# A change to a kernel

A Trainium2 kernel in raw Bass. Each change is traced through the code before it is run; then its result is given, and at the end why.

## The inputs

From the reference program:

~~~python
D_MODEL = 1024
BATCH = 1
SEQ = 512
DEPTH = 2
GRID_W = 64
CTX_LEN = 256
N_MIXERS = 2
N_ATTN_LAYERS = (DEPTH + N_MIXERS - 1) // N_MIXERS
N_RET_LAYERS = DEPTH // N_MIXERS
HEAD_DIM = 64
N_HEADS = D_MODEL // HEAD_DIM
N_KV_HEADS = N_HEADS // 4
GQA_GROUP = N_HEADS // N_KV_HEADS
WINDOW = 128
ATTN_BLOCK = 128
ATTN_PROJ = (N_HEADS + 2 * N_KV_HEADS) * HEAD_DIM
RET_HEADS = D_MODEL // 256
RET_QK_DIM = D_MODEL // RET_HEADS
RET_V_DIM = 2 * D_MODEL // RET_HEADS
RET_VWIDTH = 2 * D_MODEL
RET_CHUNK = 128
RET_PROJ = 2 * D_MODEL + 2 * RET_VWIDTH
D_FF = -(-8 * D_MODEL // (3 * 256)) * 256
ROPE_BASE = 10000.0
EPS = 1e-6
NEG_INF = -1e30
HY_WIDTH = D_MODEL // 4
HY_GROUPS = 4
ATT_WIDTH = D_MODEL // 2
ATT_HEADS = 4
ATT_HEAD_DIM = ATT_WIDTH // (2 * ATT_HEADS)
POOL_WINDOWS = (2, 4, 8, 16)
POOL_WIDTH = D_MODEL - HY_WIDTH - ATT_WIDTH
POOL_GROUP = POOL_WIDTH // len(POOL_WINDOWS)
IN_WIDTH = 3 * HY_WIDTH + 3 * ATT_WIDTH + POOL_WIDTH
ROPE_THETA = 500000.0
def setup_inputs(seed=0):
    out = dict(first_inputs(seed))
    for name, value in second_inputs(seed + 1).items():
        if name != "x":
            out[name + "_2"] = value
    return out
def setup_inputs(seed=0):
    import zlib
    import numpy as np
    out = dict(_drawn_inputs(seed))
    spreads = {}
    factors = {'norm1_g': 4.291,
     'norm2_g': 4.164,
     'attn_q_norm': 8.0,
     'attn_k_norm': 8.0,
     'attn_sink': 8.0,
     'ret_gn_g': 6.874,
     'hy_conv_b_2': 3.981,
     'hy_fb1_2': 5.807,
     'hy_freq1_2': 5.002,
     'hy_fb2_2': 4.341,
     'hy_freq2_2': 5.056,
     'att_lq1_2': 8.0,
     'att_lk1_2': 4.78,
     'att_lk2_2': 9.41,
     'att_subln_g_2': 3.531,
     'pool_b_2': 7.455,
     'pool_scale_2': 3.926,
     'moe_bgc_2': 5.582,
     'moe_bgf_2': 28.236,
     'ple_bg_2': 27.55,
     'att_lq2_2': 3.278}
    for name, (base, spread) in spreads.items():
        noise = np.random.default_rng([zlib.crc32(name.encode()), seed]).standard_normal(out[name].shape)
        drawn = base * np.exp(spread * noise) if base else spread * noise
        out[name] = jnp.asarray(drawn.astype(out[name].dtype))
    for name, factor in factors.items():
        out[name] = (out[name] * factor).astype(out[name].dtype)
    return out
~~~

## The kernel

This version passes the check below. Parts that the changes do not touch are left out, as marked.

~~~python
import math
from contextlib import ExitStack
import numpy as np
import concourse.bass as bass
from concourse import mybir
from concourse.alu_op_type import AluOpType as ALU
F32 = mybir.dt.float32
F32R = mybir.dt.float32r
ACT = mybir.ActivationFunctionType
AX = mybir.AxisListType
P = 128
D = 1024
S = 512
L = 256
# ... lines 15 to 26 left out
NB = 13056
# ... lines 28 to 36 left out
for _n, _w in (("cc", 16), ("ada_b", 96), ("n1", 16), ("n2", 16), ("qn", 1), ("kn", 1), ("sink", 16), ("dl", 8),
# ... lines 38 to 58 left out
    def then_inc(self, sem, by):
        return self
# ... lines 61 to 64 left out
    def wait_ge(self, sem, value):
        if self.met.get(sem.name, 0) < value:
            self.met[sem.name] = value
            if self.e is not None:
                self.e.wait_ge(sem, value)
    def matmul(self, o, w, x, first, last):
        return NOTHING if self.e is None else self.e.matmul(o, w, x, start=first, stop=last)
    def transpose(self, o, x, ident):
        return NOTHING if self.e is None else self.e.transpose(o, x, ident)
    def activation(self, *a, **k):
        return NOTHING if self.e is None else self.e.activation(*a, **k)
    def tensor_copy(self, *a):
        return NOTHING if self.e is None else self.e.tensor_copy(*a)
    def tensor_tensor(self, *a):
        return NOTHING if self.e is None else self.e.tensor_tensor(*a)
# ... lines 80 to 100 left out
        return 0 if self.e is None else self.e.value_load(x, min_val=low, max_val=high)
# ... lines 102 to 106 left out
    def done(self, *events, by=1):
        self.n += by
        for event in events:
            self.table[event] = self.n
        return self.sem, by
    def mark(self, event):
        self.table[event] = self.n
    def at(self, event):
        return self.sem, self.value(event)
    def value(self, event):
        return self.table[event] if self.sure else self.table.get(event, 0)
    def now(self):
        return self.sem, self.n
class Ring:
    def __init__(self, aps):
        self.aps, self.n, self.place, self.back, self.before = aps, 0, {}, {}, ()
# ... lines 123 to 128 left out
    def of(self, name):
        return self.aps[self.place.get(name, 0) % len(self.aps)]
# ... lines 131 to 133 left out
    def give(self, name, *counts):
        self.back[self.place.get(name, -1)] = counts
    def behind(self, name, q):
        return self.back.get(self.place[name] + 1 + q - len(self.aps), ())
def build(nc, io, out):
    ctx = ExitStack()
    with ctx:
# ... lines 141 to 152 left out
        BF = sb("BF", [P, NB])
# ... lines 154 to 157 left out
        IDT = sb("IDT", [P, P])
        MEAN = {n: sb(f"MEAN{n}", [P, P]) for n in (128, 512, 1024)}
        BD64 = sb("BD64", [P, P])
        SM = sb("SM", [P, 1100])
# ... lines 162 to 166 left out
        HD = nc.dram_tensor("placed_in", (NBLK * P, D), F32, kind="Internal").ap()
        OD = nc.dram_tensor("placed_out", (NBLK * P, D), F32, kind="Internal").ap()
# ... lines 169 to 181 left out
        XP = [(0, 0, S), (1, S, L)]
        XO = XP[:1]
        pe_done, act_done, dve_done, pool_done = (signal("s_" + n) for n in ("pe", "act", "dve", "pool"))
# ... lines 185 to 188 left out
        ada_in = [signal(f"l_a{z}") for z in range(12)]
        bank = ring([PS[:, i, :] for i in range(8)])
        small = [0]
        def sm(n):
# ... lines 193 to 195 left out
            return SM[:, a:a + n]
        def scr(i, n=512):
            return SCR[:, i, 0:n]
        def pc(name, a=0, n=1):
            c = PCOLS[name][0] + a
            return PRM[:, c:c + n]
        EPS6, EPS5, ONE = sm(1), sm(1), sm(1)
        class Weights:
            def __init__(self):
                n = len(UNITS)
                self.raw_aps = [RAW[:, i, :] for i in range(2)] + [BF[:, 6824 + 1024 * i:7848 + 1024 * i] for i in range(3)]
# ... lines 207 to 262 left out
        def hi_upto(act, event):
            while W.high < W.open["act"]:
# ... lines 265 to 274 left out
                act.activation(hi, W.raw_aps[W.raw[u]], ACT.Copy).then_inc(*act_done.done(("hi", u)))
# ... lines 276 to 305 left out
        def act_constants(act, name, place, at, event):
            src = io[name]
            act.dma_start(BF[:, at:at + src.shape[1]], src).then_inc(*const_in[place].done(event, by=16))
        def take_bank(pe, name, n=512):
            o = bank.take(name)[:, 0:n]
            for count in bank.empty(name):
                pe.wait_ge(*count)
            return o
        def pe_project(pe, key, kt, parts, x, ready=None):
            outs = [take_bank(pe, key + (j,), n) for j, _, n in parts]
# ... lines 316 to 331 left out
        def pe_outputs(pe, key, kt, parts, x, ready, order=None):
            order = order or range(kt)
            outs = [[take_bank(pe, key + (m, j), n) for j, _, n in parts] for m in range(2)]
# ... lines 335 to 361 left out
        def pe_tokens(pe, key, tl, us):
            j, c = (0, tl * P) if tl < 4 else (1, (tl - 4) * P)
            o = take_bank(pe, key)
# ... lines 365 to 386 left out
        def pe_mean(pe, s, j, n):
            o = take_bank(pe, ("mean", s, j), n)
# ... lines 389 to 402 left out
            dve.wait_ge(*dve_done.now())
        def dve_norm(dve, s, k, j, n, A, B, *counts):
            h = h_ring.take(("h", s, k, j))[:, 0:n]
            for count in (*h_ring.empty(("h", s, k, j)), *counts):
                dve.wait_ge(*count)
            r = sq_ring.of(("rr", s, j))[:, 0:n]
            dve.scalar_tensor_tensor(h, XS[j][:, k, :], A[:, k:k + 1], r, ALU.mult, ALU.mult).then_inc(
                *dve_done.done(("h", s, k, j)))
            if k == 7:
                sq_ring.give(("rr", s, j), dve_done.now())
        def dve_norm_lo(dve, s, k, j, n, B):
            if k % 2:
                return
            h = h_ring.of(("h", s, k, j))[:, 0:n]
            dve.wait_ge(*dve_done.at(("h", s, k, j)))
            dve.wait_ge(*act_done.at(("hi", s, k, j)))
            dve.scalar_tensor_tensor(HS[j].lo[:, k, :], h, B[:, k:k + 1], HS[j].hf[:, k, :], ALU.add, ALU.subtract).then_inc(
                *dve_done.done(("lo", s, k, j)))
            h_ring.give(("h", s, k, j), dve_done.now())
        def act_norm(act, s, k, j, n, B):
            h = h_ring.of(("h", s, k, j))[:, 0:n]
            act.wait_ge(*dve_done.at(("h", s, k, j)))
            act.activation(HS[j].hi[:, k, :], h, ACT.Identity, bias=B[:, k:k + 1]).then_inc(*act_done.done(("hi", s, k, j)))
            if k % 2:
                act.wait_ge(*act_done.now())
                act.activation(h, h, ACT.Identity, bias=B[:, k:k + 1]).then_inc(*act_done.done(("hb", s, k, j)))
        def pool_norm(pool, s, k, j, n):
            if k % 2 == 0:
                return
            h = h_ring.of(("h", s, k, j))[:, 0:n]
            pool.wait_ge(*act_done.at(("hb", s, k, j)))
            pool.tensor_tensor(HS[j].lo[:, k, :], h, HS[j].hf[:, k, :], ALU.subtract).then_inc(
                *pool_done.done(("lo", s, k, j)))
            h_ring.give(("h", s, k, j), pool_done.now())
        def free_h(eng, s):
            eng.wait_ge(*pe_done.at(("h used", s)))
        def rms_pe(pe, s, parts):
            for j, _, n in parts:
                pe_mean(pe, s, j, n)
        def rms_act(act, s, parts, B, before):
            for j, _, n in parts:
                act_root(act, s, j, n, EPS6)
            free_h(act, before)
            for j, _, n in parts:
                for k in range(8):
                    act_norm(act, s, k, j, n, B[:, 8 * j:8 * j + 8])
        def rms_dve(dve, s, parts, A, B, before):
            for j, _, n in parts:
                dve_root(dve, s, j, n)
            free_h(dve, before)
            for j, _, n in parts:
                for k in range(8):
                    dve_norm(dve, s, k, j, n, A[:, 8 * j:8 * j + 8], B[:, 8 * j:8 * j + 8])
                    dve_norm_lo(dve, s, k, j, n, B[:, 8 * j:8 * j + 8])
        def rms_pool(pool, s, parts, before):
            free_h(pool, before)
            for j, _, n in parts:
                for k in range(8):
                    pool_norm(pool, s, k, j, n)
        def dve_residual(dve, s, m, parts, gate, before):
            for j, _, n in parts:
                dve.wait_ge(*pe_done.at((s, "out", m, j)))
                if before is not None:
                    dve.wait_ge(*dve_done.at(("x", before, j, m)))
                x = XS[j][:, m, :]
                dve.scalar_tensor_tensor(x, bank.of((s, "out", m, j))[:, 0:n], gate(j, m), x, ALU.mult, ALU.add).then_inc(
                    *dve_done.done(("x", s, j, m)))
                bank.give((s, "out", m, j), dve_done.now())
        RING = [BF[:, i * 1024:i * 1024 + 1024] for i in range(12)]
# ... lines 472 to 477 stand in the diff
        def sp_ada(sp):
            load_unit(sp, 0)
            load_unit(sp, 1)
            for m in range(48):
                if m >= 12:
                    sp.wait_ge(*pe_done.at(("ada", m - 12)))
                sp.dma_start(RING[m % 12], io["ada0"][m]).then_inc(*ada_in[m % 12].done(("ada", m), by=16))
                if m in (16, 20, 24):
                    load_unit(sp, 2 + (m - 16) // 4)
        def sp_ada1(sp, m):
            sp.wait_ge(*(dve_done.at(("ada1", m - 6)) if m >= 6 else dve_done.at("attention over")))
            sp.dma_start(RING1[m % 6], io["ada1"][m]).then_inc(*ada_in[m % 6].done(("ada1", m), by=16))
        def pe_ada(pe):
# ... lines 491 to 508 stand in the diff
            act.dma_start(XF[:, :], io["xt"]).then_inc(*x_in.done("x", by=16))
            act.wait_ge(*prm_in.at("all"))
            act.wait_ge(*dve_done.at("constants"))
            act.activation(cact, pc("cc", 0, 16), ACT.Silu).then_inc(*act_done.done("cact"))
            act.activation(IDR[:, :], IDT[:, :], ACT.Copy).then_inc(*act_done.done("idr"))
            for k in range(8):
# ... lines 515 to 529 stand in the diff
            A, B = AB[i][q // 3]
            dve.scalar_tensor_tensor(A[:, 8 * j:8 * j + 8], mods[i][:, j, 8 * (q + 1):8 * (q + 2)], 1.0,
                                     pc("n2" if q else "n1", 8 * i, 8), ALU.add, ALU.mult).then_inc(*dve_done.done())
            dve.tensor_copy(B[:, 8 * j:8 * j + 8], mods[i][:, j, 8 * q:8 * q + 8]).then_inc(*dve_done.done(("AB", i, q)))
        def dve_ada(dve):
            dve.memset(EPS6, 1e-6).then_inc(*dve_done.done())
            dve.memset(EPS5, 1e-5).then_inc(*dve_done.done())
            dve.memset(ONE, 1.0).then_inc(*dve_done.done())
            for n in MEAN:
                dve.memset(MEAN[n][:, :], 1.0 / n).then_inc(*dve_done.done())
            dve.memset(BD64[:, :], 0.0).then_inc(*dve_done.done())
            dve.wait_ge(*dve_done.now())
            dve.memset(BD64[0:64, 0:64], 1.0 / 64).then_inc(*dve_done.done())
            dve.memset(BD64[64:128, 64:128], 1.0 / 64).then_inc(*dve_done.done("constants"))
            dve.wait_ge(*prm_in.at("all"))
            for k in range(8):
# ... lines 546 to 559 stand in the diff
            dve.wait_ge(*dve_done.now())
# ... lines 561 to 571 stand in the diff
            dve_scales(dve, 0, 3, 1)
        def dve_ada1(dve, m):
            dve.wait_ge(*const_in["c_f"].at("crow"))
            dve.wait_ge(*act_done.at("crow"))
            dve.wait_ge(*ada_in[m % 6].at(("ada1", m)))
            for j in range(2 if m < 16 else 1):
                if m:
                    dve.wait_ge(*dve_done.at(("ada1", m - 1, min(j, 1 if m < 17 else 0))))
                dve.tensor_tensor_reduce(DUMP[j], RING1[m % 6], CROW[:, j, :], 1.0, 0.0, ALU.mult, ALU.add,
                                         mods[1][:, j, m:m + 1]).then_inc(*dve_done.done(("ada1", m), ("ada1", m, j)))
            if m == 47:
                dve.wait_ge(*dve_done.now())
                for j, n in ((0, 48), (1, 16)):
                    dve.tensor_tensor(mods[1][:, j, 0:n], mods[1][:, j, 0:n], pc("ada_b", 48, n), ALU.add).then_inc(
                        *dve_done.done())
                dve.wait_ge(*dve_done.now())
                dve_scales(dve, 1, 0, 0)
                dve_scales(dve, 1, 0, 1)
                dve_scales(dve, 1, 3, 0)
        def pool_ada(pool):
            lo_upto(pool, "pool", "start")
            for j, _, n in XP:
                for k in range(8):
                    pool_norm(pool, "att", k, j, n)
        COS, SIN = BF[:, 0:512], BF[:, 512:1024]
        MSK = BF[:, 1024:1280].rearrange("p (a b) -> p a b", a=2)
        kD = BF[:, 1280:4352].rearrange("p (a t) -> p a t", a=4)
        vD = BF[:, 4352:5888].rearrange("p (a g d) -> p a g d", a=6, g=4)
        qT = [BF[:, 5888 + 1536 * i:7424 + 1536 * i].rearrange("p (a t) -> p a t", a=2) for i in range(2)]
        PR = ring([BF[:, 8960 + 640 * i:9600 + 640 * i] for i in range(6)])
        OP = [Pair(12288, 4, S), Pair(16384, 4, L)]
        nsink = sm(16)
        mx, nm, ss, es, rs = sm(8), sm(8), sm(8), sm(8), sm(8)
        def hn(i, role, j):
            a = 2304 * (i % 2) + 768 * ("sq", "q1", "rr").index(role)
            flat = SCR[:, :, :].rearrange("p a b -> p (a b)")
            return flat[:, a:a + S] if j == 0 else flat[:, a + S:a + T_ALL]
        HEADS = [("k", m) for m in range(2)] + [("q", 2 * g + m) for g in range(4) for m in range(2)]
        def head_dst(key, j):
            what, m = key
            if what == "k":
                return hn(m, "q1", j)
            c0, n = ((0, S), (S, L))[j]
            return qT[m // 2 % 2][:, m % 2, c0:c0 + n]
        def pe_head(pe, key):
            pe_project(pe, key, 8, XP, h_pair, h_ready("att"))
        def pe_head_mean(pe, key):
            i = HEADS.index(key)
            for j, _, n in XP:
                o = take_bank(pe, ("hm", key, j), n)
                pe.wait_ge(*act_done.at(("hsq", key, j)))
                pe.matmul(o, BD64[:, :], hn(i, "sq", j), True, True).then_inc(*pe_done.done(("hm", key, j)))
        def act_head(act, key):
            i = HEADS.index(key)
            for j, _, n in XP:
                hi_upto(act, key + (j,))
                act.wait_ge(*pe_done.at(key + (j,)))
                if i >= 2:
                    act.wait_ge(*(pool_done if j == 0 else dve_done).at(("head", HEADS[i - 2], j)))
                act.activation(hn(i, "sq", j), bank.of(key + (j,))[:, 0:n], ACT.Square).then_inc(
                    *act_done.done(("hsq", key, j)))
        def act_head_root(act, key):
            i = HEADS.index(key)
            for j, _, n in XP:
                act.wait_ge(*pe_done.at(("hm", key, j)))
                act.activation(hn(i, "rr", j), bank.of(("hm", key, j))[:, 0:n], ACT.Sqrt, bias=EPS6).then_inc(
                    *act_done.done(("hrr", key, j)))
                bank.give(("hm", key, j), act_done.now())
        def act_keys(act, m):
            for j, c0, n in XP:
                act.wait_ge(*(pool_done if j == 0 else dve_done).at(("head", ("k", m), j)))
                for g in range(2):
                    for h2 in range(2):
                        act.activation(kD[64 * h2:64 * h2 + 64, 2 * m + g, c0:c0 + n],
                                       hn(m, "q1", j)[64 * g:64 * g + 64, :], ACT.Copy).then_inc(*act_done.done())
            act_done.mark(("keys", m))
        def dve_head(dve, key):
            i = HEADS.index(key)
            for j, _, n in XP:
# ... lines 651 to 656 left out
                dve.tensor_scalar(hn(i, "q1", j), bank.of(key + (j,))[:, 0:n], pc("kn" if key[0] == "k" else "qn"), None,
                                  ALU.mult).then_inc(*dve_done.done(("hq1", key, j)))
                bank.give(key + (j,), dve_done.now())
        def dve_head_root(dve, key):
            i = HEADS.index(key)
            for j, _, n in XP:
# ... lines 663 to 714 left out
        def pe_values(pe, g, blk):
# ... lines 716 to 727 left out
            for jt in range(len(keys)):
# ... lines 729 to 733 left out
                for hh in range(4):
                    pe.wait_ge(*pool_done.at(("p", g, 4 * blk + hh)))
                    t = pe.transpose(tb[:, hh * P:(hh + 1) * P], PR.of(("p", g, 4 * blk + hh))[:, jt * P:(jt + 1) * P],
                                     IDT[:, :])
# ... lines 738 to 774 left out
        def pe_att_out(pe, g):
            a = 2 * (g % 2)
            for m in range(8):
                pe_project(pe, ("att", "out", g, m), 2, XP, lambda k, j: OP[j].pair(a + k),
                           lambda k, j: [pool_done.at(("o", g, b)) for b in (range(4) if j == 0 else (4, 5))])
            pe_done.mark(("o used", g))
        def act_att(act):
# ... lines 782 to 784 left out
            for tl in range(6):
                hi_upto(act, ("vt", tl))
                act.wait_ge(*pe_done.at(("vt", tl)))
                act.activation(vD[:, tl, :, :], bank.of(("vt", tl))[:, 0:256].rearrange("p (g d) -> p g d", g=4),
                               ACT.Copy).then_inc(*act_done.done(("v", tl)))
# ... lines 790 to 809 left out
        def act_exp(act, g, it):
# ... lines 811 to 819 left out
            act.activation(es[:, c:c + 1], pc("sink", h), ACT.Exp, bias=nm[:, c:c + 1]).then_inc(
                *act_done.done(("es", g, it)))
        def act_values(act, g, blk):
            n = 2 + span(blk)[2] // P
            for jt in range(1, n, 2):
# ... lines 825 to 828 left out
                act.activation(o, PS[:, 4, :], ACT.Copy).then_inc(*act_done.done(("pT", g, blk, jt)))
# ... lines 830 to 835 left out
            act.activation(sv[64:128], av[:, :, 1, :], ACT.Copy).then_inc(*act_done.done())
            act.activation(sv[0:64], av[:, :, 0, :], ACT.Copy).then_inc(*act_done.done(("acc", g, blk)))
# ... lines 838 to 841 left out
            act.activation(o.hi[:, a:a + 2, c:c + P], sv, ACT.Copy).then_inc(*act_done.done(("ohi", g, blk)))
        def act_att_out(act, g):
            for m in range(8):
                hi_upto(act, ("att", "out", g, m, 1))
                if g == 3:
                    for j, _, n in XP:
                        act_square(act, "ff0", m, j, n, XS[j][:, m, :], dve_done.at(("x", "att", 3, j, m)))
        def dve_att(dve):
            dve.tensor_scalar(nsink, pc("sink", 0, 16), -1.0, None, ALU.mult).then_inc(*dve_done.done())
# ... lines 851 to 907 left out
        def dve_att_out(dve, g):
            for m in range(8):
                for j, _, n in XP:
# ... lines 911 to 915 left out
                    dve.scalar_tensor_tensor(x, bank.of(key)[:, 0:n], mods[0][:, j, 16 + m:17 + m], x, ALU.mult, ALU.add
# ... lines 917 to 920 left out
            if g == 3:
                for j, _, n in XP:
# ... lines 923 to 958 left out
        ZERO = BF[:, 12544:13056]
# ... lines 960 to 973 left out
        def act_ff(act, s, i, parts, before, following, square):
            rms_act(act, s, parts, AB[i][1][1], before)
            for c, nf in enumerate(CHUNKS):
                for f in range(nf):
# ... lines 978 to 988 left out
                    for j, _, n in parts:
# ... lines 990 to 993 left out
                        act.activation(A_PAIR[j].hi[:, f, :], act_ring.of((s, c, f, j))[:, 0:n], ACT.Copy).then_inc(
# ... lines 995 to 1006 left out
        def dve_ff(dve, s, i, parts, before, before_x, following, square):
            rms_dve(dve, s, parts, AB[i][1][0], AB[i][1][1], before)
            for c, nf in enumerate(CHUNKS):
# ... lines 1010 to 1020 left out
                for m in range(8):
                    for j, _, n in parts:
# ... lines 1023 to 1026 left out
                        dve.scalar_tensor_tensor(x, bank.of(key)[:, 0:n], mods[i][:, j, 40 + m:41 + m], x, ALU.mult, ALU.add
# ... lines 1028 to 1058 left out
        RC = BF[:, 0:1024].rearrange("p (a t) -> p a t", a=2)
        RS = BF[:, 1024:2048].rearrange("p (a t) -> p a t", a=2)
        DIF = BF[:, 2048:2944]
        qR = BF[:, 2944:3968].rearrange("p (a t) -> p a t", a=2)
        kR = BF[:, 3968:5504].rearrange("p (a t) -> p a t", a=2)
        vR = BF[:, 5504:8576].rearrange("p (a t) -> p a t", a=6)
        ST = BF[:, 8576:11648].rearrange("p (a t) -> p a t", a=6)
        M1 = BF[:, 11648:12544]
# ... lines 1067 to 1076 left out
        def pe_ret(pe):
            rms_pe(pe, "ret", XP)
            for h in range(4):
                for isk, m in ret_qk():
                    parts = XP if isk else XO
# ... lines 1082 to 1088 left out
                for j in range(6):
                    o = take_bank(pe, ("rs", h, j))
# ... lines 1091 to 1095 left out
                for e in range(4):
                    o = take_bank(pe, ("ro", h, e))
# ... lines 1098 to 1104 left out
                o = take_bank(pe, ("rmean", h))
# ... lines 1106 to 1110 left out
                o = take_bank(pe, ("rvar", h))
# ... lines 1112 to 1121 left out
        def act_ret(act):
            rms_act(act, "ret", XP, AB[1][0][1], "ff0")
            act.wait_ge(*dve_done.at("e1"))
            act.activation(e2, e1, ACT.Exp).then_inc(*act_done.done("e2"))
            for h in range(4):
# ... lines 1127 to 1134 left out
                for isk, m in ret_qk():
                    hi_upto(act, ("rqk", h, isk, m, 0))
                    if isk:
# ... lines 1138 to 1140 left out
                        act.activation(kR[:, m, S:T_ALL], bank.of(("rqk", h, 1, m, 1))[:, 0:L], ACT.Copy).then_inc(
                            *act_done.done(("rqk", h, 1, m, 1)))
                        bank.give(("rqk", h, 1, m, 1), act_done.now())
                for half in range(2):
                    for tl in range(6):
# ... lines 1146 to 1149 left out
                        act.activation(vR[:, tl, half * 256:half * 256 + 256], bank.of(("rv", h, half, tl))[:, 0:256],
                                       ACT.Copy).then_inc(*act_done.done(("rv", h, half, tl)))
                        bank.give(("rv", h, half, tl), act_done.now())
                hi_upto(act, ("rv", h, 1, 5))
                for e in range(4):
# ... lines 1155 to 1157 left out
                    act.activation(OS[e], bank.of(("ro", h, e)), ACT.Copy).then_inc(*act_done.done(("ro", h, e)))
# ... lines 1159 to 1179 left out
                for e in range(4):
# ... lines 1181 to 1183 left out
                    act.activation(YP.hi[:, e, :], OS[e], ACT.Copy).then_inc(*act_done.done(("ry", h, e)))
# ... lines 1185 to 1188 left out
        def dve_ret(dve):
            rms_dve(dve, "ret", XP, AB[1][0][0], AB[1][0][1], "ff0")
            dl = pc("dl", 0, 8)
# ... lines 1192 to 1221 left out
            for h in range(4):
# ... lines 1223 to 1256 left out
                for e in range(4):
                    dve.wait_ge(*act_done.at(("rsq", h, e)))
                    dve.scalar_tensor_tensor(OS[e], OS[e], pc("gn", 4 * h + e), RR, ALU.mult, ALU.mult).then_inc(
# ... lines 1260 to 1264 left out
                for m in range(8):
# ... lines 1266 to 1269 left out
                    dve.scalar_tensor_tensor(x, bank.of(key), mods[1][:, 0, 16 + m:17 + m], x, ALU.mult, ALU.add).then_inc(
# ... lines 1271 to 1275 left out
        def pool_ret(pool):
            rms_pool(pool, "ret", XP, "ff0")
            for h in range(4):
                pool.wait_ge(*act_done.at(("M1", h)))
                pool.tensor_tensor(M1[:, 384:512], M1[:, 384:512], IDT[:, :], ALU.add).then_inc(*pool_done.done())
# ... lines 1281 to 1305 left out
        def pe_layer_norm(pe, s):
            o = take_bank(pe, ("mu", s))
# ... lines 1308 to 1310 left out
        def pe_variance(pe, s):
            o = take_bank(pe, ("mean", s, 0))
# ... lines 1313 to 1339 left out
        def ln_parts(name, i):
            a = 8 * i if name != "ln0" else 0
            return pc(name + "g", a, 8), pc(name + "b", a, 8)
        def h_stage(i):
            return "ln0" if i == 0 else ("ln2", 0)
        COS2, SIN2 = BF[:, 0:512], BF[:, 512:1024]
        ICN = BF[:, 1024:2048].rearrange("p (a t) -> p a t", a=2)
        ALT = BF[:, 2048:2049]
        pw, lq, wg = BF[:, 2056:2312], BF[:, 2312:2568], BF[:, 2568:2728]
        VK = BF[:, 2728:6824].rearrange("p (a b c) -> p a b c", a=4, b=2)
        q2 = BF[:, 6824:8872].rearrange("p (a t) -> p a t", a=4)
        k2 = BF[:, 8872:10920].rearrange("p (a t) -> p a t", a=4)
        vv = BF[:, 10920:12968].rearrange("p (a t) -> p a t", a=4)
        WIN = BF[:, 6824:8872].rearrange("p (a t) -> p a t", a=4)
        ZT = BF[0:33, 8872:9384]
        fws = BF[0:33, 9384:9448], BF[0:64, 9448:9512]
        fw3 = BF[0:64, 9512:10024]
# ... lines 1357 to 1362 left out
        rn, la, subg = SM[:, 488:490], SM[:, 490:494], SM[:, 494:495]
        nlam = la[:, 3:4]
        mx2, nm2, ss2, rs2 = (SM[:, 496 + 4 * k:500 + 4 * k] for k in range(4))
        vn = SM[:, 512:1024]
# ... lines 1367 to 1396 left out
        def pe_mix(pe, i):
# ... lines 1398 to 1400 left out
            for m in range(6):
# ... lines 1402 to 1404 left out
                elif m < 5:
                    if m == 1:
                        take_bank(pe, ("fsum", i))
# ... lines 1408 to 1416 left out
            for c in range(2):
                for k in range(4):
                    o = take_bank(pe, ("vkT", i, c, k))
                    pe.wait_ge(*dve_done.at(("vT", i)))
                    pe.transpose(o[:, 0:P], vT[:, c, k * P:k * P + P], IDT[:, :]).then_inc(*pe_done.done(("vkT", i, c, k)))
            for c in range(2):
                pe_project(pe, ("pu", i, c), 8, XO, h_pair)
            for c in range(2):
                o = take_bank(pe, ("pw", i, c))
# ... lines 1426 to 1431 left out
        def pe_hidden(pe, i, z, x):
            o = take_bank(pe, ("fh", i, z))
# ... lines 1434 to 1436 left out
        def pe_filter(pe, i, k):
            o = take_bank(pe, ("fk", i, k))
# ... lines 1439 to 1452 left out
        def pe_transform(pe, i):
            pe.wait_ge(*act_done.at(("vk", i)))
            pe.wait_ge(*pool_done.at(("vk", i, 3)))
            o = take_bank(pe, ("alt", i))
# ... lines 1457 to 1459 left out
            for m in range(4):
                u = next_unit(pe)
                for cs in range(2):
                    o = take_bank(pe, ("ft", i, m, cs))
# ... lines 1464 to 1466 left out
            hb = [take_bank(pe, ("hb", i, c)) for c in range(2)]
# ... lines 1468 to 1503 left out
        def pe_values2(pe, i, h):
# ... lines 1505 to 1511 left out
            for j in range(4):
# ... lines 1513 to 1515 left out
                for q in range(4):
                    pe.wait_ge(*dve_done.at(("mix", i, 4 * h + q)))
                    t = pe.transpose(tb[:, q * P:q * P + P], AR[(4 * h + q) % 8][:, j * P:j * P + P], IDT[:, :])
# ... lines 1519 to 1525 left out
        def act_put(act, i, k, x, *counts):
            for count in counts:
                act.wait_ge(*count)
            act.activation(Y2.hi[:, k, :], x, ACT.Copy).then_inc(*act_done.done(("y", i, k)))
        def act_mix(act, i):
            act.wait_ge(*const_in["c_a"].at(("c_2", i)))
            act.activation(WG[:, 0, :], wg, ACT.Copy).then_inc(*act_done.done(("wg", i)))
            act.wait_ge(*zero_out.at("all"))
            act_hidden(act, i, 0)
            for m in range(6):
                hi_upto(act, ("u", i, m, 0))
                act.wait_ge(*pe_done.at(("u", i, m, 0)))
                act.activation(uh[:, m, 1:513], bank.of(("u", i, m, 0)), ACT.Copy).then_inc(*act_done.done(("u", i, m)))
# ... lines 1539 to 1546 left out
            for half in range(2):
                for tl in range(4):
# ... lines 1549 to 1551 left out
                    act.activation(vv[:, tl, half * 256:half * 256 + 256], bank.of(key)[:, 0:256], ACT.Copy).then_inc(
# ... lines 1553 to 1555 left out
            for c in range(2):
                for k in range(4):
                    o = bank.of(("vkT", i, c, k))[:, 0:P]
                    act.wait_ge(*pe_done.at(("vkT", i, c, k)))
                    act.activation(VK[:, k, 0, c * P:c * P + P], o, ACT.Copy).then_inc(*act_done.done())
                    act.activation(VK[:, k, 1, c * P:c * P + P], o, ACT.Copy).then_inc(*act_done.done(("vk", i)))
# ... lines 1562 to 1567 left out
            act.activation(vn[0:1, :], bank.of(("alt", i))[0:1, :], ACT.Copy).then_inc(*act_done.done(("vn", i)))
            bank.give(("alt", i), act_done.now())
            for m in range(4):
                for cs in range(2):
                    act.wait_ge(*dve_done.at(("ft", i, m - 2) if m >= 2 else ("pm", i, 1)))
                    act.wait_ge(*pe_done.at(("ft", i, m, cs)))
                    act.activation(FTV[m % 2][:, 256 * cs:256 * cs + 256], bank.of(("ft", i, m, cs))[:, 0:256], ACT.Copy
# ... lines 1575 to 1609 left out
        def act_rot(act, i, m, x):
# ... lines 1611 to 1616 left out
            act.activation(rot_set(m)[0], x, ACT.Copy).then_inc(*act_done.done(("qk", i, m)))
# ... lines 1618 to 1620 left out
        def act_values2(act, i, h):
            for j in range(4):
                if j % 2:
# ... lines 1624 to 1626 left out
                    act.activation(AT2[1], PS[:, 1, :], ACT.Copy).then_inc(*act_done.done(("aT", i, h, j)))
# ... lines 1628 to 1631 left out
            act.activation(o, PS[:, 7, :], ACT.Copy).then_inc(*act_done.done(("oc", i, h)))
# ... lines 1633 to 1639 left out
        def dve_mix(dve, i):
# ... lines 1641 to 1666 left out
            for c in range(6):
                w = [pc("cw", 18 * i + 6 * k + c) for k in range(3)]
                o = x0[:, c, :] if c < 2 else CONV
                dve.wait_ge(*act_done.at(("u", i, c)))
                dve.tensor_scalar(o, uh[:, c, 0:512], w[0], pc("cb", 6 * i + c), ALU.mult, ALU.add).then_inc(*dve_done.done())
# ... lines 1672 to 1705 left out
            for c in range(2):
# ... lines 1707 to 1711 left out
                dve.scalar_tensor_tensor(o, vT[:, c, :], pc("hb", 2 * i + c), o, ALU.mult, ALU.add).then_inc(*dve_done.done())
                own()
                dve.tensor_tensor(o, o, x0[:, c, :], ALU.mult).then_inc(*dve_done.done(("y", i, c)))
            for z in range(2):
                dve.tensor_tensor_reduce(SM[:, 1028:1092], lq[:, 128 * z:128 * z + 64], lq[:, 128 * z + 64:128 * z + 128],
# ... lines 1717 to 1722 left out
            dve.tensor_scalar(subg, pc("sub", i), 1.0 - lam, None, ALU.mult).then_inc(*dve_done.done())
# ... lines 1724 to 1726 left out
                    for m in qk_tiles(("before", it)):
# ... lines 1728 to 1735 left out
                    for m in qk_tiles(("after", it)):
# ... lines 1737 to 1775 left out
        def dve_hidden(dve, i, z):
            a, k = HID[z]
            fb, fr = pc(("fb1", "fb2")[z], i)[0:64, :], pc(("fr1", "fr2")[z], i)[0:64, :]
# ... lines 1779 to 1797 left out
        def dve_pooling(dve, i, c):
# ... lines 1799 to 1832 left out
            dve.tensor_scalar(y, bank.of(("pw", i, c)), pc("pb", 2 * i + c), pc("psc", 2 * i + c), ALU.add, ALU.mult).then_inc(
# ... lines 1834 to 1890 left out
        LTB = BF[:, 12072:12072 + 128 + 15 * NBLK]
# ... lines 1892 to 1894 left out
        LGT = SM[:, 512:592].rearrange("p (a c) -> p a c", a=4)
        def region(a, n):
            return SM[:, a + 128:a + 128 + n]
# ... lines 1898 to 1901 left out
        M1s, M2s, CM, QQ = (SM[:, c:c + 64] for c in (832, 896, 960, 1024))
        NBL, TOT, ZZ = SM[:, 512:528], SM[:, 576:592], [SM[:, 528:552], SM[:, 552:576]]
        pos = SM[:, 512:520]
        sig_ring = ring([scr(0), scr(1), scr(2), scr(3)])
        TOK = BF[:, 2728:6824].rearrange("p (a f) -> p a f", a=4)
# ... lines 1907 to 1911 left out
        def act_embed(act, i, m):
# ... lines 1913 to 1918 left out
            act.activation(s, bank.of(key), ACT.Sigmoid, bias=pc("pleb", 8 * i + m)).then_inc(*act_done.done(("sg", i, m)))
# ... lines 1920 to 1933 left out
        def pe_route(pe, i):
            s = ("ln1", i)
            o = take_bank(pe, ("lg", i))
# ... lines 1937 to 1942 left out
            o = take_bank(pe, ("lgT", i))
            pe.wait_ge(*act_done.at(("lg", i)))
            for tl in range(4):
                t = pe.transpose(o[:, 20 * tl:20 * tl + 20], LGS[0:20, tl * P:tl * P + P], IDT[0:20, 0:20])
# ... lines 1947 to 1949 left out
            o = take_bank(pe, ("pl", i))
# ... lines 1951 to 1955 left out
            for tl in range(4):
                for z in range(2):
                    o = take_bank(pe, ("tk", i, tl, z))
# ... lines 1959 to 1970 left out
        def act_route(act, i):
            act.wait_ge(*pe_done.at(("lg", i)))
            act.activation(LGS[0:20, :], bank.of(("lg", i))[0:20, :], ACT.Copy).then_inc(*act_done.done(("lg", i)))
# ... lines 1974 to 1976 left out
            for z in range(2):
                act.wait_ge(*const_in[f"pt{z}"].at(("pt", i)))
                act.activation(PT.hi[:, z, :], PTS[z], ACT.Copy).then_inc(*act_done.done(("pt", i, z)))
# ... lines 1980 to 1998 left out
        def act_tokens(act, i, tl):
            act.wait_ge(*pe_done.at(("tk", i, tl, 1)))
            act.activation(TOK[:, tl, 512:1024], bank.of(("tk", i, tl, 1)), ACT.Copy).then_inc(*act_done.done(("tk", i, tl)))
            bank.give(("tk", i, tl, 1), act_done.now())
        def dve_route(dve, i):
# ... lines 2004 to 2027 left out
            for tl in range(4):
                tt(LGT[:, tl, :], lgp[:, tl, :], pc("mb", 20 * i, 20), ALU.add)
# ... lines 2030 to 2129 left out
        XB = [BF[:, 10024 + 1024 * z:11048 + 1024 * z] for z in range(2)]
# ... lines 2131 to 2134 left out
        def pe_turn_block(pe, i, n):
            for z in range(2):
                o = take_bank(pe, ("xt", i, n, z))
                pe.wait_ge(*xb_in[n % 2].at(("xb", i, n)))
                for q in range(4):
                    t = pe.transpose(o[:, q * P:q * P + P], XB[n % 2][:, (4 * z + q) * P:(4 * z + q + 1) * P], IDT[:, :])
                t.then_inc(*pe_done.done(("xt", i, n, z)))
        def pe_way_in(pe, i, n):
            o = take_bank(pe, ("wi", i, n))
# ... lines 2144 to 2150 left out
        def pe_way_out(pe, i, n):
            o = take_bank(pe, ("at", i, n))
            pe.wait_ge(*dve_done.at(("av", i, n)))
            for q in range(2):
                t = pe.transpose(o[:, q * P:q * P + P], HV[n % 2][:, q * P:q * P + P], IDT[:, :])
# ... lines 2156 to 2158 left out
            o = [take_bank(pe, ("eo", i, n, z)) for z in range(2)]
# ... lines 2160 to 2165 left out
        def pe_experts(pe, i):
# ... lines 2167 to 2172 left out
            mu = take_bank(pe, ("mu", s))
# ... lines 2174 to 2178 left out
            for tl in range(4):
                for z in range(2):
# ... lines 2181 to 2185 left out
                    for k in range(4):
                        t = pe.transpose(o[:, k * P:k * P + P], TOK[:, 2 * (tl % 2), (4 * z + k) * P:(4 * z + k + 1) * P],
                                         IDT[:, :])
# ... lines 2189 to 2201 left out
        def act_turn_block(act, i, n):
            for z in range(2):
# ... lines 2204 to 2206 left out
                act.activation(XTP[n % 2].hi[:, 4 * z:4 * z + 4, :], bank.of(("xt", i, n, z)).rearrange("p (k t) -> p k t", k=4),
                               ACT.Copy).then_inc(*act_done.done(("xt", i, n, z)))
# ... lines 2209 to 2222 left out
        def act_way_out(act, i, n):
# ... lines 2224 to 2226 left out
            act.activation(ATP[n % 2].hi[:, :, :], bank.of(("at", i, n))[:, 0:256].rearrange("p (k t) -> p k t", k=2), ACT.Copy
# ... lines 2228 to 2236 left out
            act.activation(OB[n % 2][:, 0:512], bank.of(("eo", i, n, 0)), ACT.Copy).then_inc(*act_done.done(("ob", i, n)))
# ... lines 2238 to 2241 left out
        def act_experts(act, i):
# ... lines 2243 to 2247 left out
            for tl in range(4):
                g = 2 * (tl % 2)
                act.wait_ge(*got_in[g].at(("g", i, tl)))
                act.activation(TOK[:, g, :], TOK[:, g, :], ACT.Copy, scale=w1[:, tl:tl + 1]).then_inc(
# ... lines 2252 to 2279 left out
            dve.tensor_tensor(a.lo[:, :, :], bank.of(("at", i, n))[:, 0:256].rearrange("p (k t) -> p k t", k=2), a.hf[:, :, :],
                              ALU.subtract).then_inc(*dve_done.done(("at", i, n)))
# ... lines 2282 to 2307 left out
        def pe_program(pe):
# ... lines 2309 to 2311 left out
            pe_ff(pe, "ff0", 0, XP, "ret")
# ... lines 2313 to 2320 left out
        def act_program(act):
# ... lines 2322 to 2326 left out
            act.activation(BF[:, 9088:11136], BF[:, 9088:11136], ACT.Silu).then_inc(*act_done.done("crow"))
            act_ff(act, "ff0", 0, XP, "att", "ret", True)
# ... lines 2329 to 2345 left out
        def dve_program(dve):
# ... lines 2347 to 2349 left out
            dve_ff(dve, "ff0", 0, XP, "att", "att", "ret", True)
# ... lines 2351 to 2364 left out
        def pool_program(pool):
            pool_ada(pool)
            pool_att(pool)
            pool_ff(pool, "ff0", 0, XP, "att")
# ... lines 2369 to 2384 left out
        for _ in range(2):
# ... lines 2386 to 2398 left out
def shape_constants():
# ... lines 2400 to 2433 left out
    win2 = np.concatenate([win, wb], 1).reshape(4, P, 512).transpose(1, 0, 2).reshape(P, 2048)
# ... lines 2435 to 2446 left out
    z[0:33] = np.concatenate([tl, np.cos(wpos * bands), -np.sin(wpos * bands)], 1).T
# ... lines 2448 to 2457 left out
    c["dft"] = np.stack(blocks).reshape(4, 8, P, P).transpose(0, 2, 1, 3).reshape(4, P, 1024).astype(f)
    IC, IS = C * (2 / 1024), Sn * (2 / 1024)
    IC[0] = 1 / 1024
    IS[0] = np.where(t % 2 == 0, 1, -1) / 1024
    c["idft"] = np.stack([IC, IS]).reshape(4, 2, P, S).transpose(0, 2, 1, 3).reshape(4, P, 1024).astype(f)
    lower = np.where(p[:, None] < p[None], 1.0 / P, 0.0)
    c["c_m"] = np.concatenate([lower, np.repeat(np.arange(NBLK), 15)[None] + np.zeros((P, 1))], 1).astype(f)
    return {k: np.ascontiguousarray(x) for k, x in c.items()}
def _units(blocks):
    return blocks.reshape(-1, UB, P, P).transpose(0, 2, 1, 3).reshape(-1, P, UB * P)
def _mk(w):
    k, m = w.shape
    return w.reshape(k // P, P, m // P, P).transpose(2, 0, 1, 3).reshape(-1, P, P)
def _out(w, order=None):
    b = _mk(w).reshape(8, -1, P, P)
    if order:
        b = b[:, list(order)]
    return np.concatenate([b[0, :-1], b[1, :-1], b[0, -1:], b[1, -1:], b[2:].reshape(-1, P, P)], 0)
def _km(w):
    k, m = w.shape
    return w.reshape(k // P, P, m // 256, 2, P).transpose(2, 0, 3, 1, 4).reshape(-1, P, P)
def _cols(v):
    return v.reshape(-1, P).T
def _rows(v):
    return np.broadcast_to(v.reshape(1, -1), (P, v.size))
def _top(v):
    o = np.zeros((P, v.shape[1]), v.dtype)
    o[:v.shape[0]] = v
    return o
def layouts(a):
    g = {}
    cat = np.concatenate
    g["xt"] = cat([a[n][0].T.reshape(8, P, -1).transpose(1, 0, 2).reshape(P, -1) for n in ("x", "ctx")], 1)
    cols = {
        "cc": np.stack([_cols(a["c"][0]), _cols(a["c_ctx"])], 2).reshape(P, 16),
        "ada_b": cat([_cols(a["ada_b"][i]) for i in range(2)], 1),
        "n1": _cols(a["norm1_g"]), "n2": _cols(a["norm2_g"]),
        "qn": np.tile(a["attn_q_norm"][0], 2)[:, None], "kn": np.tile(a["attn_k_norm"][0], 2)[:, None],
        "sink": _rows(a["attn_sink"][0]), "dl": _rows(a["ret_decay_logit"][0]),
        "gn": _cols(a["ret_gn_g"][0]),
        "ln0g": _cols(a["ln0_g_2"]), "ln0b": _cols(a["ln0_b_2"]),
        "ln1g": _cols(a["ln1_g_2"]), "ln1b": _cols(a["ln1_b_2"]),
        "ln2g": _cols(a["ln2_g_2"]), "ln2b": _cols(a["ln2_b_2"]),
        "cw": _cols(a["hy_conv_w_2"]), "cb": _cols(a["hy_conv_b_2"]), "hb": _cols(a["hy_bias_2"]),
        "fr1": _top(a["hy_freq1_2"].T), "fb1": _top(a["hy_fb1_2"].T),
        "fr2": _top(a["hy_freq2_2"].T), "fb2": _top(a["hy_fb2_2"].T),
        "sub": a["att_subln_g_2"].T,
        "pb": _cols(a["pool_b_2"]), "psc": _cols(a["pool_scale_2"]), "pleb": _cols(a["ple_bg_2"]),
        "mb": cat([_rows(a[n][i]) for i in range(2) for n in ("moe_bgc_2", "moe_bgf_2")], 1),
    }
    prm = np.zeros((P, NPRM), np.float32)
    for n, (at, w) in PCOLS.items():
        prm[:, at:at + w] = cols[n]
    g["prm"] = prm
    g["crow"] = _rows(cat([a["c"][0], a["c_ctx"]], 0))
    qkv = a["attn_w_qkv"][0]
    wo = a["attn_w_o"][0]
    g["att"] = _units(cat([_mk(qkv[:, 1024:1280]), _km(qkv[:, 1280:1536]), _mk(qkv[:, 0:256]),
                           *[b for g_ in range(4) for b in (
                               [_mk(qkv[:, 256 * g_ + 256:256 * g_ + 512])] if g_ < 3 else []) + [
                               _mk(wo[256 * g_:256 * g_ + 256])]]], 0))
    r, wo = a["ret_w_qkvg"][0], a["ret_w_o"][0]
    g["ret"] = _units(cat([b for h in range(4) for b in (
        _mk(r[:, 256 * h:256 * h + 256]), _mk(r[:, 1024 + 256 * h:1280 + 256 * h]),
        _km(r[:, 2048 + 512 * h:2560 + 512 * h]), _mk(r[:, 4096 + 512 * h:4608 + 512 * h]),
        _out(wo[512 * h:512 * h + 512]))], 0))
    wgs = [cat([a["moe_wgc_2"][i], a["moe_wgf_2"][i]], 1).reshape(8, P, 20) for i in range(2)]
    pws = np.zeros((2, 2, 2, 64, 2, 64), np.float32)
    for h in range(2):
        pws[:, :, h, :, h, :] = a["pool_w_2"].reshape(2, 2, 2, 64, 64)[:, :, h]
# ... lines 2528 to 2534 stand in the diff
            blocks += [_mk(w[:, 2 * P * f0:2 * P * (f0 + nf)]), _out(a["ffn_w_out"][i][P * f0:P * (f0 + nf)])]
            f0 += nf
        g[f"ff{i}"] = _units(cat(blocks, 0))
        w = a["w_in_2"][i]
        qk = [w[:, a_ + P * h:a_ + P * h + P] for h in range(4) for a_ in (768, 1280)]
        g[f"win{i}"] = _units(cat([_mk(w[:, 0:768]), *[_mk(z) for z in qk[0:2]], _km(w[:, 1792:2304]),
                                   _mk(w[:, 2304:2560])], 0))
        g[f"wqk{i}"] = _units(cat([_mk(z) for z in qk[2:]], 0))
        g[f"wout{i}"] = _units(_out(a["w_out_2"][i], OUT_ORDER))
        wg_, wp = _mk(a["ple_wg_2"][i]).reshape(8, 8, P, P), _mk(a["ple_wp_2"][i]).reshape(8, 2, P, P)
        g[f"ple{i}"] = _units(cat([wg_, wp], 1).reshape(-1, P, P))
        w = cat([a["moe_w1_2"][i], a["moe_w3_2"][i]], 2).reshape(16, 4, 2, P, 512).transpose(0, 1, 3, 2, 4)
        g[f"moe{i}"] = cat([w.reshape(16, 4, P, 1024), a["moe_w2_2"][i].reshape(16, 2, P, 1024)], 1).reshape(
            16 * EU, P, 1024)
        g[f"pt{i}"] = a["p_2"][i, 0].T.reshape(2, P, S).transpose(1, 0, 2)
        g[f"c_2{i}"] = cat([c2["c_2"], pws[i].reshape(2, P, P).transpose(1, 0, 2).reshape(P, 256),
                            *[_rows(a[n][i]) for n in ("att_lq1_2", "att_lk1_2", "att_lq2_2", "att_lk2_2")],
                            wgs[i].transpose(1, 0, 2).reshape(P, 160)], 1)
        g[f"c_f{i}"] = cat([c2["c_f"], _top(a["hy_fw1_2"][i]), _top(a["hy_fw2_2"][i]), _top(a["hy_fw3_2"][i])], 1)
    g.update({k: v for k, v in c2.items() if k not in ("c_2", "c_f")})
    return {k: np.ascontiguousarray(v) for k, v in g.items()}
def kernel(**inputs):
    import numpy as _np
    import concourse.bacc as _bacc
    from concourse.bass_utils import run_bass_kernel_spmd as _run
    a = {k: _np.asarray(v) for k, v in inputs.items()}
    nc = _bacc.Bacc("TRN2", target_bir_lowering=False, num_devices=1)
    arrays, io = {}, {}
    for name, v in layouts(a).items():
        arrays[f"in_{name}"] = v
        io[name] = nc.dram_tensor(f"in_{name}", v.shape, mybir.dt.from_np(v.dtype), kind="ExternalInput").ap()
    out = nc.dram_tensor("out_0", (P, 8, S), F32, kind="ExternalOutput").ap()
    build(nc, io, out)
    r = _run(nc, [arrays], core_ids=[0])
    got = r.results[0]["out_0"]
    return got.transpose(2, 1, 0).reshape(1, S, D)
~~~

## The check

Each version is built for the chip and then run in the instruction-level simulator with its race detector on. The run must end, and the outputs must be finite and agree with the reference within bounds. A version can fail by a data race, a semaphore race, a deadlock, NaN or inf, wrong values, a read of memory that it has not written, or a refusal by the build. The simulator fills memory that was never written with NaN and refuses most reads of bytes that still belong to an earlier tile.

## Change 1, to the kernel above

~~~diff
--- before.py
+++ after.py
@@ -472,6 +472,7 @@
         RING1 = [BF[:, 2944 + i * 1024:3968 + i * 1024] for i in range(6)]
         CROW = BF[:, 9088:11136].rearrange("p (j k) -> p j k", j=2)
         DUMP = SCR[:, 4:6, :].rearrange("p a b -> p (a b)"), SCR[:, 6:8, :].rearrange("p a b -> p (a b)")
+        ADA = [CROW[:, 0, 0:512], SM[:, 512:1024]]
         cact = sm(16)
         mods = [sm(96).rearrange("p (j m) -> p j m", j=2) for _ in range(2)]
         AB = [[(sm(16), sm(16)) for _ in range(2)] for _ in range(2)]
@@ -491,18 +492,27 @@
             pe.wait_ge(*prm_in.at("all"))
             pe.wait_ge(*dve_done.at("constants"))
             pe.wait_ge(*act_done.at("cact"))
-            for c in range(6):
+            for c in range(12):
                 o = take_bank(pe, ("ada", c))
-                for q in range(8):
-                    m = 8 * c + q
-                    pe.wait_ge(*ada_in[m % 12].at(("ada", m)))
-                    for k in range(8):
-                        t = pe.matmul(o[:, 2 * q:2 * q + 2], RING[m % 12][:, k * P:k * P + P], cact[:, 2 * k:2 * k + 2],
-                                      k == 0, k == 7)
-                    t.then_inc(*pe_done.done(("ada", m)))
-                if c == 1:
+                for q in range(4):
+                    r = 4 * c + q
+                    pe.wait_ge(*ada_in[r % 12].at(("ada", r)))
+                    u = RING[r % 12].rearrange("p (k c) -> p k c", k=2)
+                    pe.matmul(o[0:2, :], cact[:, 4 * q:4 * q + 2], u[:, 0, :], q == 0, False)
+                    pe.matmul(o[0:2, :], cact[:, 4 * q + 2:4 * q + 4], u[:, 1, :], False, q == 3).then_inc(
+                        *pe_done.done(("ada", r)))
+                if c:
+                    pe_ada_turn(pe, c - 1)
+                if c == 4:
                     rms_pe(pe, "att", XP)
                     pe_done.mark(("h used", "start"))
+            pe_ada_turn(pe, 11)
+        def pe_ada_turn(pe, c):
+            o = take_bank(pe, ("adaT", c))
+            pe.wait_ge(*act_done.at(("ada", c)))
+            for q in range(4):
+                t = pe.transpose(o[:, 2 * q:2 * q + 2], ADA[c % 2][0:2, q * P:q * P + P], IDT[0:2, 0:2])
+            t.then_inc(*pe_done.done(("adaT", c)))
         def act_start(act):
             act.dma_start(PRM[:, :], io["prm"]).then_inc(*prm_in.done(by=16))
             act.dma_start(IDT[:, :], io["ident"]).then_inc(*prm_in.done("all", by=16))
@@ -515,15 +525,25 @@
                 for j, _, n in XP:
                     act_square(act, "att", k, j, n, XS[j][:, k, :], x_in.at("x"))
             hi_upto(act, "start")
+        def act_ada_row(act, c):
+            act.wait_ge(*pe_done.at(("ada", 4 * c + 3)))
+            if c >= 2:
+                act.wait_ge(*pe_done.at(("adaT", c - 2)))
+            act.activation(ADA[c % 2][0:2, :], bank.of(("ada", c))[0:2, :], ACT.Copy).then_inc(*act_done.done(("ada", c)))
+            bank.give(("ada", c), act_done.now())
         def act_ada(act):
             act_start(act)
+            for c in range(5):
+                act_ada_row(act, c)
             for j, _, n in XP:
                 act_root(act, "att", j, n, EPS6)
             B = AB[0][0][1]
             act.wait_ge(*dve_done.at(("AB", 0, 0)))
-            for j, _, n in XP:
-                for k in range(8):
+            todo = [(k, j, n) for j, _, n in XP for k in range(8)]
+            for c in range(5, 12):
+                for k, j, n in todo[3 * (c - 5):3 * (c - 4)]:
                     act_norm(act, "att", k, j, n, B[:, 8 * j:8 * j + 8])
+                act_ada_row(act, c)
             act.wait_ge(*pe_done.at(("ada", 37)))
             act_constants(act, "c_l0", "c_a", 0, "c_l0")
         def dve_scales(dve, i, q, j):
@@ -546,14 +566,14 @@
                 for j, _, n in XP:
                     dve_add(dve, "att", k, j, n)
             def turned(c):
-                dve.wait_ge(*pe_done.at(("ada", 8 * c + 7)))
+                dve.wait_ge(*pe_done.at(("adaT", c)))
                 for j in range(2):
-                    v = bank.of(("ada", c))[:, 0:16].rearrange("p (m j) -> p j m", j=2)[:, j, :]
-                    dve.tensor_tensor(mods[0][:, j, 8 * c:8 * c + 8], v, pc("ada_b", 8 * c, 8), ALU.add).then_inc(
+                    v = bank.of(("adaT", c))[:, 0:8].rearrange("p (m j) -> p j m", j=2)[:, j, :]
+                    dve.tensor_tensor(mods[0][:, j, 4 * c:4 * c + 4], v, pc("ada_b", 4 * c, 4), ALU.add).then_inc(
                         *dve_done.done())
-                bank.give(("ada", c), dve_done.now())
-            turned(0)
-            turned(1)
+                bank.give(("adaT", c), dve_done.now())
+            for c in range(4):
+                turned(c)
             dve.wait_ge(*dve_done.now())
             dve_scales(dve, 0, 0, 0)
             dve_scales(dve, 0, 0, 1)
@@ -561,11 +581,11 @@
             A, B = AB[0][0]
             for j, _, n in XP:
                 dve_root(dve, "att", j, n)
-            for j, _, n in XP:
-                for k in range(8):
+            todo = [(k, j, n) for j, _, n in XP for k in range(8)]
+            for c in range(4, 12):
+                for k, j, n in todo[2 * (c - 4):2 * (c - 3)]:
                     dve_norm(dve, "att", k, j, n, A[:, 8 * j:8 * j + 8], B[:, 8 * j:8 * j + 8])
                     dve_norm_lo(dve, "att", k, j, n, B[:, 8 * j:8 * j + 8])
-            for c in range(2, 6):
                 turned(c)
             dve.wait_ge(*dve_done.now())
             dve_scales(dve, 0, 3, 0)
@@ -2528,7 +2548,7 @@
     c2 = shape_constants()
     for i in range(2):
         w = a["ada_w"][i]
-        g[f"ada{i}"] = w.T.reshape(48, P, D) if i else w.reshape(8, P, 48, P).transpose(2, 1, 0, 3).reshape(48, P, D)
+        g[f"ada{i}"] = w.T.reshape(48, P, D) if i else w.reshape(4, 2, P, 12, 512).transpose(3, 0, 2, 1, 4).reshape(48, P, D)
         w = a["ffn_w_in"][i].reshape(D, 2, NF, P).transpose(0, 2, 1, 3).reshape(D, 2 * DFF)
         f0, blocks = 0, []
         for nf in CHUNKS:
~~~

### Trace

1. The diff in order.
- New `ADA`: two row buffers, `CROW[:, 0, 0:512]` in BF and `SM[:, 512:1024]`.
- `pe_ada`: 12 groups of 4 units, `cact` stationary, output `o[0:2, :]`. New `pe_ada_turn` transposes four [2,128] pieces into `("adaT", c)`. The means move to c == 4.
- `act_ada_row`: PSUM to `ADA[c % 2][0:2, :]`, and gives the bank. `act_ada`: rows 0 to 4 before the roots, rows 5 to 11 among the norms.
- `turned`: reads 8 columns of the `adaT` bank and fills 4 columns of `mods[0]`. Four calls come before AB, eight among the norms.
- `layouts`: `ada0` is repacked.

2. Layout. `w.reshape(4, 2, P, 12, 512).transpose(3, 0, 2, 1, 4)` gives (12, 4, 128, 2, 512), reshaped to 48 units of [128, 1024]. Unit r = 4c+q holds input rows 256q + 128k + p and output columns 512c to 512c+511. The kernel views it as `u[:, k, :]` and multiplies by `cact[:, 4*q:4*q+2]` for k=0 and `cact[:, 4*q+2:4*q+4]` for k=1, which are input blocks 2q and 2q+1. The last group c=11, q=3 uses cact columns 12 to 15 and unit 47. The indices agree.

3. Matmul shapes. Stationary is [128, 2], moving [128, 512], output [2, 512] fp32, exactly one 2 KiB bank. Start is set at q=0 on the first matmul only, stop at q=3 on the second. One group is open per bank. Each transpose takes [2,128] with a 2x2 identity and yields [128,2] at columns 2q. Column 2q+j is output block 4c+q for row j, and `turned` reads it as (m j) into `mods[0][:, j, 4c:4c+4]`. Correct.

4. Banks. Could the interleaved takes block each other? Takes run ada0, ada1, T0, ada2, T1, ada3, T2, ada4 in places 0 to 7. T3 at place 8 needs ada0, given by Activation row 0. The means at 9 and 10 need ada1 and T0. T0 is given by `turned(0)`, which needs only T0 and the earlier adds. Place 11, ada5, needs ada2. Place 20, T8, needs T4, given in `turned(4)`. T11 at place 25 needs ada8, which row 8 gives before row 11. No cycle appears.

5. Engine order. Row 4 waits for unit 19 and T2, both issued by PE before the means. `act_root` follows row 4. `act_norm` waits for AB, which needs T3, which needs row 3, already done. DVE takes 2 norms per `turned`, 16 over c = 4 to 11. Activation takes 3 per row, slices 0:3 to 18:21, all 16 covered. With rows 5 and 6 behind norms 0 to 5, DVE at c=5 waits for T5, which needs row 5. Row 5 comes after norms 0 to 2. Norm 2 needs DVE norm 2, which DVE issues at c=5 before `turned(5)`. DVE reaches c=5 after `turned(4)`, which needs T4 and row 4. Row 6 needs norms 3 to 5. DVE norms 4 and 5 come at c=6, before `turned(6)` but after `turned(5)`, which row 5 satisfies. Row 7 needs norms 6 to 8. DVE norm 8 comes at c=8, after `turned(7)`, which waits for T7, and T7 waits for row 7.

6. Is that last item a cycle? `act_ada` at c=5 runs todo[0:3] and then row 5; at c=6 todo[3:6] and row 6; at c=7 todo[6:9] and row 7. Norm index 8 waits for `dve_done.at(("h", ...))` of index 8. DVE at c=4 runs 0,1; c=5 2,3; c=6 4,5; c=7 6,7 then `turned(7)`; c=8 runs 8,9. `turned(7)` waits for `("adaT", 7)`, whose turn waits for `act_done.at(("ada", 7))`, which follows norm 8 on Activation's in-order queue. So Activation waits for DVE norm 8, DVE waits for T7, and PE waits for row 7. The cycle is closed on every schedule, unless something earlier stops the run.

7. ADA[0]. Who else holds its bytes? `CROW = BF[:, 9088:11136]`, so ADA[0] is BF columns 9088 to 9599, partitions 0 and 1. `RING` is BF[i*1024:i*1024+1024] for 12 slots. Slot 8 is 8192 to 9215 and slot 9 is 9216 to 10239. ADA[0] covers the last 128 columns of slot 8 and the first 384 of slot 9.

8. What orders them? SP issues units 0 to 11 with no wait (`if m >= 12`), so units 8 and 9 are loaded at the start. Row 0 on Activation waits for `pe_done.at(("ada", 3))` only. PE then has waited on `ada_in` for units 0 to 3, not 8 or 9. The Trainium skill on DMA says nothing orders DMAs across the engines, and that only the full completion count says a transfer's data has landed. Thus the row 0 write and the DMA write of unit 8 are unordered: a write-write race.

9. Later trips. PE reads slot 8 for unit 8 in c=2, after T0, which waited for row 0. If the DMA landed first, its first two partitions hold projected rows and the product is wrong. If it landed later, the transpose of T0 can read weights. Row 2 writes ADA[0] again after unit 11, while SP may refill slot 8 with unit 20 once unit 8 is used. That too is unordered.

10. ADA[1] is SM columns 512 to 1023. The printed later users, `vn` and `LGT` among them, belong to phases after this one. The `sm()` limit is left out, and the verdict does not need it.

11. Ranking. The row 0 overlap arises in the first group, before the norms begin, and no wait covers it on any schedule. The cycle of step 6 comes at row 7, much later. The forecast is that the race detector reports ADA[0] against the ring DMA first, with the hang second and wrong modulation values also in store.

Verdict before the run: it fails with a data race (chance of passing: 2 in 100).

### Result

The version failed with a data race.

~~~text
RaceCondition: Single-core race (core 0)
WRITE(BF) without proper synchronization with prior op WRITE(BF) that updates l_a8 to 32, but this WRITE only waited on l_a8 >= 16. The prior op is SDMA packets on HWDGE queue of SP (qSPDynamicHW) engines 0,1,2,3,4,5,6,7,8,9,10,11,12,13,14,15 (#23 on engine 0).
Prior Instruction I-85 :  SP DMACopy wait:S[s_pe]>=10 out=[dt.float32@BF_set+8192:[[13056, 128], [1, 1024]]] in=[dt.float32@in_ada0_set+2621440:[[1024, 128], [1, 1024]]] queue=qSPDynamicHW mode=Copy oob_is_err=True cce_op=AluOpType.bypass single_packet=False ant_dge_precooked=True  update:S[l_a8]+=16
Current Instruction I-3415 : ACT Activation wait:S[s_pe]>=13 out=[dt.float32@BF_set+9088:[[13056, 2], [1, 512]]] in=[dt.float32@PS_set+1536:[[4096, 2], [1, 512]], 0, 1, 0] func=ActivationFunctionType.Copy  update:S[s_act]++1
~~~

## Trying a fix

Step 9 found this pair: I-85 is unit 20 (2621440 / 131072) refilling slot 8 after `s_pe` 10; I-3415 is row 2, bank 3, waiting for 13, not `l_a8` 32. `ADA[0]` must leave `RING`; columns past 12288 do. Step 6's cycle needs mending too.

~~~diff
--- before.py
+++ after.py
@@ -473,5 +473,5 @@
         CROW = BF[:, 9088:11136].rearrange("p (j k) -> p j k", j=2)
         DUMP = SCR[:, 4:6, :].rearrange("p a b -> p (a b)"), SCR[:, 6:8, :].rearrange("p a b -> p (a b)")
-        ADA = [CROW[:, 0, 0:512], SM[:, 512:1024]]
+        ADA = [BF[:, 12288:12800], SM[:, 512:1024]]
         cact = sm(16)
         mods = [sm(96).rearrange("p (j m) -> p j m", j=2) for _ in range(2)]
@@ -584,5 +584,5 @@
             todo = [(k, j, n) for j, _, n in XP for k in range(8)]
             for c in range(4, 12):
-                for k, j, n in todo[2 * (c - 4):2 * (c - 3)]:
+                for k, j, n in todo[3 * (c - 4):3 * (c - 3)]:
                     dve_norm(dve, "att", k, j, n, A[:, 8 * j:8 * j + 8], B[:, 8 * j:8 * j + 8])
                     dve_norm_lo(dve, "att", k, j, n, B[:, 8 * j:8 * j + 8])
~~~

`RING` ends at 12288, so no ring DMA touches `ADA[0]`. With three norms per turn, DVE issues norms 0 to 3(c-3)-1 before `turned(c)`, while row c needs only those below 3(c-4). Its low halves need at most Activation norms that follow row c, never T(c). The remaining risk is a left-out early user of columns 12288 to 12799: `ZERO` overlaps them, but so does the last `PR` slot, so its use is likely later. Chance of passing: 76 in 100.

The patched version passed the check.

The pass confirms both hunks together: the reported race is gone and no deadlock appears; neither hunk ran alone, and no chip ran it. The patch cures the overlap and keeps both row buffers and the interleaving, though DVE's norms now end at c=9, so `turned(10)` and `turned(11)` have none beside them. That columns 12288 to 12799 have no early user was a guess at left-out lines, and the check raised nothing against it.

## Why change 1 failed

The deciding rule is in the message and in the Trainium skill on DMA: only the full completion count shows that a transfer's data has landed. Before the change SP's ring DMAs filled slots 8 and 9 in this phase, each refill held until PE had used the old unit, and no printed Activation instruction wrote those two slots; Activation's `c_l0` DMA starts at column 0 and waits for PE's unit 37.

A chip would be harmed: the row can overwrite landed weights, or the DMA can overwrite the row before its transpose.

The trace in hindsight. The forecast was right. Steps 7 and 9 decided it, and step 9's last lines name the reported pair. Step 11 put weight on another: "The row 0 overlap arises in the first group"; the message reports row 2. Step 8's row 0 against unit 8, and step 11's "no wait covers it on any schedule", rest on the printed waits alone, since `hi_upto` runs before row 0 and is partly left out; no report shows that pair, so neither is borne out. The bank places of step 4 hold. Step 6's cycle follows from the printed order, but the failing run stopped before it, so no run showed it; the patched version has neither the overlap nor the cycle. Step 10 left `SM` open because of the left-out `sm()` lines; the pass raised nothing there.

To carry over. When a new staging row is carved out of an existing view, compute its columns against every buffer live in that phase, ring refills included. Where they overlap, check that the row's writer is ordered after the earlier DMA into those bytes and after the readers of what it brought, and that the next refill is ordered after the row's own readers.
